# A change to a kernel

A Trainium2 kernel in Tile for eight cores. Each change is traced through the code before it is run; then its result is given, and at the end why.

## The inputs

From the reference program:

~~~python
D_MODEL = 1024
BATCH = 1
SEQ = 2048
DEPTH = 1
CTX_LEN = 256
GRID_W = 64
ATT_HEADS = 8
ATT_KV_HEADS = 2
ATT_GROUP = ATT_HEADS // ATT_KV_HEADS
ATT_HEAD_DIM = 64
ATT_WIDTH = ATT_HEADS * ATT_HEAD_DIM
ATT_KV_WIDTH = ATT_KV_HEADS * ATT_HEAD_DIM
AXIS_DIM = ATT_HEAD_DIM // 2
ROPE_THETA = 10000.0
Q_BLOCK = 128
HG_HEADS = 4
HG_HEAD_DIM = 128
HG_WIDTH = HG_HEADS * HG_HEAD_DIM
MIX_WIDTH = ATT_WIDTH + HG_WIDTH
CHUNK = 64
D_FF = ((8 * D_MODEL // 3 + 255) // 256) * 256
EPS = 1e-6
IN_SIZES = (ATT_WIDTH, ATT_KV_WIDTH, ATT_KV_WIDTH, HG_WIDTH, HG_WIDTH, HG_WIDTH, HG_WIDTH, HG_WIDTH)
IN_COLS = sum(IN_SIZES)
IN_SPLIT_IDX = tuple(int(v) for v in np.cumsum(IN_SIZES)[:-1])
kernel_name = "hymba_gqa_hgrn2_prefix_dit_block"
_drawn_inputs = setup_float32
def setup_float32(seed: int = 0) -> dict:
    key = jax.random.key(0)
    ks = jax.random.split(key, 17)
    nrm = lambda k, shape, s: jax.random.normal(k, shape, jnp.float32) * s
    return {
        "x": nrm(ks[0], (BATCH, SEQ, D_MODEL), 1.0),
        "c": nrm(ks[1], (BATCH, D_MODEL), 1.0),
        "ctx": nrm(ks[2], (BATCH, CTX_LEN, D_MODEL), 1.0),
        "c_ctx": nrm(ks[3], (D_MODEL,), 1.0),
        "w_mod": nrm(ks[4], (DEPTH, D_MODEL, 6 * D_MODEL), 0.5 * D_MODEL ** -0.5),
        "b_mod": nrm(ks[5], (DEPTH, 6 * D_MODEL), 0.02),
        "g_norm1": 1.0 + nrm(ks[6], (DEPTH, D_MODEL), 0.02),
        "w_in": nrm(ks[7], (DEPTH, D_MODEL, IN_COLS), D_MODEL ** -0.5),
        "g_q": 1.0 + nrm(ks[8], (DEPTH, ATT_HEAD_DIM), 0.02),
        "g_k": 1.0 + nrm(ks[9], (DEPTH, ATT_HEAD_DIM), 0.02),
        "lb_raw": nrm(ks[10], (DEPTH + 1, 2, HG_WIDTH), 0.5),
        "g_hg": 1.0 + nrm(ks[11], (DEPTH, HG_HEAD_DIM), 0.02),
        "w_out": nrm(ks[12], (DEPTH, MIX_WIDTH, D_MODEL), MIX_WIDTH ** -0.5),
        "g_norm2": 1.0 + nrm(ks[13], (DEPTH, D_MODEL), 0.02),
        "w_gu": nrm(ks[14], (DEPTH, D_MODEL, 2 * D_FF), D_MODEL ** -0.5),
        "w_down": nrm(ks[15], (DEPTH, D_FF, D_MODEL), D_FF ** -0.5),
        "g_final": 1.0 + nrm(ks[16], (D_MODEL,), 0.02),
    }
def setup_float32(seed=0):
    import zlib
    import numpy as np
    out = dict(_drawn_inputs(seed))
    spreads = {}
    factors = {'ctx': 8.0,
     'c_ctx': 7.014,
     'g_norm1': 8.0,
     'g_q': 8.0,
     'g_k': 8.0,
     'lb_raw': 8.0,
     'g_hg': 8.0,
     'g_norm2': 8.0,
     'g_final': 2.861}
    for name, (base, spread) in spreads.items():
        noise = np.random.default_rng([zlib.crc32(name.encode()), seed]).standard_normal(out[name].shape)
        drawn = base * np.exp(spread * noise) if base else spread * noise
        out[name] = __import__('jax').numpy.asarray(drawn.astype(out[name].dtype))
    for name, factor in factors.items():
        out[name] = (out[name] * factor).astype(out[name].dtype)
    return out
def setup_inputs():
    return {k: jnp.asarray(v).astype(jnp.bfloat16) for k, v in setup_float32(0).items()}
~~~

## The kernel

This version passes the check below. Parts that the changes do not touch are left out, as marked.

~~~python
import ml_dtypes
import numpy as np
import concourse.bass as bass
from concourse import mybir
from concourse.libnrt import CoreAddress, get_dma_mask_from_physical, logical_to_physical_core_id
F32 = mybir.dt.float32
BF = mybir.dt.bfloat16
U8 = mybir.dt.uint8
I32 = mybir.dt.int32
ALU = mybir.AluOpType
ACT = mybir.ActivationFunctionType
AX = mybir.AxisListType
# ... lines 13 to 29 left out
def _masks():
    s = np.arange(128)
    out = np.zeros((128, 7, 2, 64), np.uint8)
    for li in range(7):
        m = 1 << li
# ... lines 35 to 37 left out
        out[:, li, 0] = same(s, second) & (((s // m) % 2) == 0)[:, None]
        out[:, li, 1] = same(s, first) & (((s // m) % 2) == 1)[:, None]
    return out
def kernel(tc, ins, outs):
    nc = tc.nc
    out = outs[0]
    V, S, G, PE, SY = nc.vector, nc.scalar, nc.gpsimd, nc.tensor, nc.sync
# ... lines 45 to 50 left out
    ins = {k: v[tuple(slice(None) for _ in v.shape)] for k, v in ins.items()}
# ... lines 52 to 60 left out
    with es:
# ... lines 62 to 64 left out
        def psum_split(nbig, nsmall):
            if psum:
                psum.pop("cm").close()
            st = ExitStack()
            kw = dict(reuse_waits="tile") if psum else {}
            psum["cm"] = st
            n = "%d%d" % (nbig, nsmall)
            psum["b"] = st.enter_context(tc.psum_pool(name="psb" + n, bufs=nbig, **kw))
# ... lines 73 to 79 stand in the diff
            return pool.tile(shape, dt, name=name, tag=share.get(name, name))
        def big(shape=(128, 1024), dt=F32):
            return psum["b"].tile(list(shape), dt, name="big", tag="big")
        def small(shape=(128, 512), dt=F32):
            return psum["s"].tile(list(shape), dt, name="sm", tag="sm")
        def rsq(dst, src, n, tag, pool):
            xe = pool.tile([128, n], F32, name=tag + "xe", tag=tag + "xe")
            y = pool.tile([128, n], F32, name=tag + "y", tag=tag + "y")
            t = pool.tile([128, n], F32, name=tag + "t", tag=tag + "t")
            V.tensor_scalar(xe[:], src, EPS, None, op0=ALU.add)
            V.tensor_scalar(t[:].bitcast(I32), xe[:].bitcast(I32), 1, None, op0=ALU.logical_shift_right)
            V.tensor_scalar(y[:].bitcast(I32), t[:].bitcast(I32), -1.0, float(0x5F3759DF), op0=ALU.mult, op1=ALU.add)
            for it in range(2):
                V.tensor_tensor(t[:], y[:], y[:], op=ALU.mult)
                V.scalar_tensor_tensor(t[:], t[:], 0.5, xe[:], op0=ALU.mult, op1=ALU.mult)
                V.scalar_tensor_tensor(y[:] if it < 1 else dst, t[:], 1.5, y[:], op0=ALU.subtract, op1=ALU.mult)
        def dep(a, b, sync=False):
            kind = mybir.DependencyClass.Sync if sync else mybir.DependencyClass.NoSync
            tc.add_manual_dep(a.ins, b.ins.name, mybir.DependencyInfo(kind, mybir.DependencyReason.DATA), reason="order")
        def wchunk():
            return wp.tile([128, 4096], BF, name="w", tag="w")
        pp = es.enter_context(tc.sbuf_pool(name="pp", bufs=4))
        pa_cm = tc.sbuf_pool(name="pa", bufs=1)
        pa = pa_cm.__enter__()
# ... lines 104 to 106 left out
        ident = T([128, 128], BF, "identb")
        identb = ident
        S.dma_start(out=ident[:], in_=ident_d[:, :])
        wm = T([128, 8, 768], BF, "wm", pa)
        wmv = wmod_d.rearrange("(k p) c -> p k c", p=128)
        for i in range(4):
            SY.dma_start(out=wm[:, 2 * i:2 * i + 2, :], in_=wmv[:, 2 * i:2 * i + 2, :])
        xt = T([128, 2, 1024], BF, "xt")
        S.dma_start(out=xt[:], in_=x_d.rearrange("(t p) d -> p t d", p=128))
        pr = T([64, 128], BF, "pr", pa)
        G.dma_start(out=pr[0:6, :], in_=ins["b_mod"].rearrange("o (r p) -> (o r) p", p=128))
        G.dma_start(out=pr[6:14, :], in_=ins["g_norm1"].rearrange("o (r p) -> (o r) p", p=128))
        G.dma_start(out=pr[14:22, :], in_=ins["g_norm2"].rearrange("o (r p) -> (o r) p", p=128))
        G.dma_start(out=pr[22:38, :], in_=ins["lb_raw"].rearrange("l d (h p) -> (l d h) p", p=128))
        G.dma_start(out=pr[38:39, :], in_=ins["g_hg"])
        ct = T([128, 2, 1024], BF, "ct", pa)
        SY.dma_start(out=ct[:], in_=ctx_d.rearrange("(t p) d -> p t d", p=128))
# ... lines 124 to 129 left out
        G.dma_start(out=gqk[:, 0, :], in_=ins["g_q"].partition_broadcast(128))
        G.dma_start(out=gqk[:, 1, :], in_=ins["g_k"].partition_broadcast(128))
# ... lines 132 to 134 left out
        masks = T([128, 7, 2, 64], U8, "masks", pa)
# ... lines 136 to 138 left out
        def load(dst, src):
            d = SY.dma_start(out=dst, in_=src)
            if len(stream) >= 2:
                dep(d, stream[-2], True)
            elif gate_on[0] is not None:
                dep(d, gate_on[0], True)
            stream.append(d)
        def load_halves(dst, src, n):
            for a in range(0, n, n // 2):
                load(dst[:, a:a + n // 2], src[:, a:a + n // 2])
        wts = {}
        def load_in():
# ... lines 151 to 154 left out
            wts["q"] = win_chunk(0)
            wts["ff"] = win_chunk(1792)
            wts["fb"] = win_chunk(2304)
            wts["hq"] = win_chunk(768)
            load(masks[:], mask_d[:, :, :, :])
# ... lines 160 to 163 left out
            wts["ctx"] = wctx
            wts["hi"] = win_chunk(1280)
            wts["g"] = win_chunk(2816)
            load(gfin[:], ins["g_final"].rearrange("(o d) -> o d", o=1).partition_broadcast(128))
        def load_out():
            wo = [wchunk() for _ in range(2)]
            for hf in range(2):
                load(wo[0][64 * hf:64 * hf + 64, :].rearrange("p (j c) -> p j c", j=4),
                     wout_d[256 * hf:256 * hf + 256, :].rearrange("(j p) c -> p j c", p=64))
            load(wo[1][:].rearrange("p (j c) -> p j c", j=4),
                 wout_d[512:1024, :].rearrange("(j p) c -> p j c", p=128))
            wts["o"] = [w[:].rearrange("p (j c) -> p j c", j=4) for w in wo]
# ... lines 176 to 187 left out
        S.preload_act_table_set("silu_and_others")
# ... lines 189 to 199 left out
        for _ in range(22):
# ... lines 201 to 222 left out
        b2 = T([128, 9], F32, "b2", pa)
# ... lines 224 to 226 left out
        a2 = T([128, 9], F32, "a2", pa)
# ... lines 228 to 279 left out
        order = ExitStack()
        order.enter_context(tc.manual_schedule(engines={mybir.EngineType.PE}))
# ... lines 282 to 286 left out
        for t_ in (KM, KC):
# ... lines 288 to 291 left out
        for t_ in (VM, VC):
            G.memset(t_[:, :, 64:128], 1.0)
        def rope(dst, src, nh, qk, tt, rstd, tag):
            t1 = T([128, nh, 64], F32, tag + "t1", pa)
            t2 = T([128, nh, 2, 2, 16], F32, tag + "t2", pa)
# ... lines 297 to 309 left out
        def keys(nm):
# ... lines 311 to 315 left out
            kv = T([128, 2, 256], F32, "kv" + nm, pa)
            S.activation(kv[:], pk[:, :, 0:256], ACT.Copy)
            rk = T([128, 2, 2], F32, "rk" + nm, pa)
            sq = T([128, 2, 2, 64], F32, "ksq", pa)
# ... lines 320 to 336 left out
            def finish():
                pt = small((128, 256), BF)
                for tt in range(2):
                    PE.transpose(pt[:, tt * 128:(tt + 1) * 128], kr[:, tt, :], identb[:])
# ... lines 341 to 344 left out
        wq_v = wts["q"][:].rearrange("p (k c) -> p k c", k=8)
        QA = [[T([128, 4, 128], BF, "QA%d%d" % (g, tt)) for tt in range(2)] for g in range(2)]
        for tt in range(2):
            G.memset(QA[1][tt][0:64, :, :], 0.0)
            G.memset(QA[0][tt][64:128, :, :], 0.0)
        def queries(tt, pq, qsb):
            rq = T([128, 8], F32, "rq%d" % tt, pa)
            sq = T([128, 8, 64], F32, "qsq", pa)
            S.activation(sq[:], qsb[:, tt, :].rearrange("p (n d) -> p n d", n=8), ACT.Square, scale=0.125)
            V.tensor_reduce(rq[:], sq[:], axis=AX.X, op=ALU.add)
            rsq(rq[:], rq[:], 8, "q", pa)
            qp = T([128, 4, 2, 64], BF, "qp%d" % tt, pa)
            rope(qp[:].rearrange("p j g d -> p g j d"), qsb[:, tt, :], 8, 0, tt, rq[:], "q")
            def finish():
                pt = small((128, 4, 128), BF)
                for j in range(4):
                    PE.transpose(pt[:, j, :], qp[:, j].rearrange("p g d -> p (g d)"), identb[:])
                S.activation(QA[0][tt][0:64, :, :], pt[0:64, :, :], ACT.Copy)
                S.activation(QA[1][tt][64:128, :, :], pt[64:128, :, :], ACT.Copy)
            return finish
        qsb = T([128, 2, 512], F32, "qsb", pa)
        def q_proj(tt):
            pq = small((128, 512))
            for k in range(8):
                PE.matmul(pq[:], lhsT=hT["x"][:, k, tt * 128:(tt + 1) * 128], rhs=wq_v[:, k, :],
                          start=(k == 0), stop=(k == 7))
            S.activation(qsb[:, tt, :], pq[:], ACT.Copy)
            return queries(tt, pq, qsb)
        tanhs = []
        def chan_proj(w, done):
            wv = wts[w][:].rearrange("p (k c) -> p k c", k=8)
            for hp in range(2):
                p = small((128, 2, 256))
                for h in range(2):
                    c = (2 * hp + h) * 128
                    for k in range(8):
                        PE.matmul(p[:, h, :], lhsT=wv[:, k, c:c + 128], rhs=hT["x"][:, k, :],
                                  start=(k == 0), stop=(k == 7))
                        yield
                done(hp, p)
        FG = T([128, 8, 256], F32, "FG", pa)
        Kd = T([128, 8, 256], BF, "Kd", pa)
        def decay_proj(d):
            tf = T([128, 4, 256], F32, "tf", pa)
            def done(hp, p):
                tanhs.append(S.activation(tf[:, 2 * hp:2 * hp + 2, :], p[:], ACT.Tanh, scale=0.5))
                for h in (2 * hp, 2 * hp + 1):
                    u = d * 4 + h
                    S.activation(FG[:, u, :], tf[:, h, :], ACT.Identity, scale=b2[:, u:u + 1], bias=a2[:, u:u + 1])
                    G.tensor_scalar(Kd[:, u, :], tf[:, h, :], nb2[:, u:u + 1], b2[:, u:u + 1], op0=ALU.mult, op1=ALU.add)
            yield from chan_proj("ff" if d == 0 else "fb", done)
        sgt = T([128, 4, 256], BF, "sgt")
        Sc = T([128, 128], F32, "Sc", pa)
        gates = [T([128, 1024], BF, "gate%d" % gi) for gi in range(2)]
        ghg = T([128, 1], F32, "ghg")
        icx = T([128, 2, 128], BF, "icx", pa)
        tcx = T([128, 256], F32, "tcx", pa)
        Q0 = T([128, 4, 256], BF, "Q0", pa)
        VI = T([128, 2, 512], BF, "VI", pa)
        def ctx_proj():
            pf = small((128, 256))
            wctx = wts["ctx"]
            for k in range(8):
                PE.matmul(pf[:], lhsT=wctx[:, k, 0:128], rhs=hT["c"][:, k, :], start=(k == 0), stop=(k == 7))
                yield
            tanhs.append(S.activation(tcx[:], pf[:], ACT.Tanh, scale=0.5))
            pi = small((128, 2, 128))
            for tt in range(2):
                for k in range(8):
                    PE.matmul(pi[:, tt, :], lhsT=hT["c"][:, k, tt * 128:(tt + 1) * 128], rhs=wctx[:, k, 128:256],
                              start=(k == 0), stop=(k == 7))
                    yield
            S.activation(icx[:], pi[:], ACT.Copy)
        def gate_silu(dst, w):
            def done(hp, p):
                tanhs.append(S.activation(dst[:, 2 * hp:2 * hp + 2, :], p[:], ACT.Silu))
            yield from chan_proj(w, done)
        def val_proj():
            whi_v = wts["hi"][:].rearrange("p (k c) -> p k c", k=8)
            for tt in range(2):
                p = small((128, 512))
                for k in range(8):
                    PE.matmul(p[:], lhsT=hT["x"][:, k, tt * 128:(tt + 1) * 128], rhs=whi_v[:, k, :],
                              start=(k == 0), stop=(k == 7))
                    yield
                    yield
                S.activation(VI[:, tt, :], p[:], ACT.Copy)
        def gate_rows():
# ... lines 433 to 435 left out
            for gi in range(2):
                for hf in range(2):
                    p = small((128, 4, 128))
                    for k in range(4):
                        c = gi * 8 + hf * 4 + k
                        PE.matmul(p[:, k, :], lhsT=gcol[:, c:c + 1].to_broadcast([128, 128]), rhs=identb[:],
                                  start=True, stop=True)
                    S.activation(gates[gi][:, hf * 512:hf * 512 + 512], p[:].rearrange("p k c -> p (k c)"), ACT.Copy)
# ... lines 444 to 453 stand in the diff
            m = 1
            while m <= 128:
                n = 256 // (2 * m)
                tv = Tc[:].rearrange("p (n two) -> p n two", two=2)
                kv4 = kcx[:].rearrange("p d (n two m) -> p d n two m", two=2, m=m)
                G.tensor_tensor(kv4[:, 0, :, 0, :], kv4[:, 0, :, 0, :], tv[:, :, 1:2].to_broadcast([128, n, m]), op=ALU.mult)
                G.tensor_tensor(kv4[:, 1, :, 1, :], kv4[:, 1, :, 1, :], tv[:, :, 0:1].to_broadcast([128, n, m]), op=ALU.mult)
                if m < 128:
                    Tn = T([128, n], F32, "Tc%d" % m, pa)
                    G.tensor_tensor(Tn[:], tv[:, :, 0], tv[:, :, 1], op=ALU.mult)
                    Tc = Tn
# ... lines 465 to 477 stand in the diff
            S.activation(Sc[:], psc[:], ACT.Copy)
            yield
        c0 = 128.0 ** -0.5
        OS = T([128, 4, 256], F32, "OS")
        QS = T([128, 8, 256], BF, "QS")
        SR = T([128, 8, 128], BF, "SR")
# ... lines 484 to 561 stand in the diff
                for si in range(2):
                    PE.matmul(p[:, u, :], lhsT=KT[:, si, u, :], rhs=VI[:, si, h * 128:(h + 1) * 128],
# ... lines 564 to 571 stand in the diff
            yield
# ... lines 573 to 584 stand in the diff
            for d in range(2):
                V.tensor_copy(chain[d][:, 7 * d, :], Sc[:])
            for i in range(7):
                for a, b, d in ((i, i + 1, 0), (7 - i, 6 - i, 1)):
                    V.scalar_tensor_tensor(chain[d][:, b, :], chain[d][:, a, :], Dr[:, a:a + 1],
                                           RS[:, a, 0:128], op0=ALU.mult, op1=ALU.add)
            SI = T([128, 8, 128], BF, "SI", pa)
            V.tensor_scalar(chain[0][:], chain[0][:], flag[:, 0:1], None, op0=ALU.mult)
            lastg[0] = V.scalar_tensor_tensor(SI[:], chain[1][:], flag[:, 1:2], chain[0][:], op0=ALU.mult, op1=ALU.add)
            with tc.collective(replica_groups=GROUPS, shared_outs=[SR[:]], sems=1) as cc:
                inc = cc.remote_dma_broadcast_einops(SR[:], SI[:], remote_sem=cc.sems[0], rearrange="R P S F -> S P R F")
                cc.wait_inc(cc.sems[0], inc, acquire=[SR[:]])
            yield
        def keyK(kt, g, rows):
            if kt < 16:
                r, tt = kt // 2, kt % 2
                return KG[rows, r, g * 256 + tt * 128: g * 256 + tt * 128 + 128]
            return KC[rows, g, (kt - 16) * 128:(kt - 15) * 128]
        def keyV(kt, g):
            if kt < 16:
                r, tt = kt // 2, kt % 2
                return VG[:, r, tt * 192 + g * 64: tt * 192 + g * 64 + 128]
            return VC[:, kt - 16, g * 64: g * 64 + 128]
        attT = [T([128, 4, 128], BF, "attT%d" % tt) for tt in range(2)]
        half = (slice(0, 64), slice(64, 128))
        NZ = [T([128, 4, 128], BF, "NZ%d" % tt) for tt in range(2)]
        for tt in range(2):
            G.memset(NZ[tt][:], 0.0)
        mxs = {}
        def pass1_chunk(tt, j, c):
            p = big((128, 2, 512))
            for g in range(2):
                lq = QA[g][tt][half[g], j, :]
                if c < 4:
                    rk_ = KG[half[g], 2 * c:2 * c + 2, g * 256:(g + 1) * 256]
                    PE.matmul(p[:, g, :].rearrange("p (r t) -> p r t", r=2), lhsT=lq, rhs=rk_, start=True, stop=True)
                else:
                    PE.matmul(p[:, g, 0:256], lhsT=lq, rhs=KC[half[g], g, :], start=True, stop=True)
            V.tensor_reduce(mxs[tt, j][:, :, c:c + 1], p[:] if c < 4 else p[:, :, 0:256], axis=AX.X, op=ALU.max)
        def pass1_main(tt):
            for j in range(4):
                mxs[tt, j] = pp.tile([128, 2, 5], F32, name="mx", tag="mx")
                for c in range(4):
                    pass1_chunk(tt, j, c)
                    yield
        def pass1_end(tt):
            for j in range(4):
                pass1_chunk(tt, j, 4)
                for g in range(2):
                    col = 64 * (1 - g)
                    last = V.tensor_reduce(NZ[tt][:, j, col:col + 1], mxs[tt, j][:, g, :], axis=AX.X, op=ALU.max, negate=True)
                yield
            ps = small((128, 4, 128), BF)
            for j in range(4):
                dep(PE.transpose(ps[:, j, :], NZ[tt][:, j, :], identb[:]), last)
            S.activation(QA[0][tt][64:65, :, :], ps[64:65], ACT.Copy)
# ... lines 641 to 677 stand in the diff
            while gens:
                for g_ in list(gens):
                    try:
                        next(g_)
                    except StopIteration:
                        gens.remove(g_)
        def seq(*gens):
            for g_ in gens:
                yield from g_
        def every(n, g_):
            for _ in g_:
                for _ in range(n):
                    yield
        def step(g_, n):
            for _ in range(n):
                if next(g_, False) is False:
                    return
        q_finish = [q_proj(0), q_proj(1)]
        d0 = decay_proj(0)
        step(d0, 24)
# ... lines 698 to 705 left out
            cc.wait_inc(cc.sems[0], i1, acquire=[KG[:]])
            cc.wait_inc(cc.sems[1], i2, acquire=[VG[:]])
        step(d0, 100)
        trans1("c", 1)
        q_finish[0]()
        kc_finish = keys("c")
        run(decay_proj(1))
# ... lines 713 to 752 stand in the diff
                PE.matmul(p[:, i, :], lhsT=onesb[:], rhs=o2[:, i * 512:(i + 1) * 512], start=True, stop=True)
            rso = T([128, 1024], F32, "rso", pb)
            dep(S.activation(rso[:], p[:].rearrange("p i c -> p (i c)"), ACT.Ln, bias=epst[:]), pre[0])
            S.activation(rso[:], rso[:], ACT.Exp, scale=-0.5)
            V.tensor_tensor(rso[:], rso[:], OSf, op=ALU.mult)
            V.scalar_tensor_tensor(hgT[:].rearrange("p h t -> p (h t)"), rso[:], ghg[:],
                                   sgt[:].rearrange("p h t -> p (h t)"), op0=ALU.mult, op1=ALU.mult)
            yield
        x1 = T([128, 2, 1024], F32, "x1", pb)
        h2 = [T([128, 8, 128], BF, "h2%d" % tt, pb) for tt in range(2)]
        ms2 = T([128, 4], F32, "ms2", pb)
        wo_v = wts["o"]
        def post(tt):
            p = big((128, 2, 512))
# ... lines 767 to 776 stand in the diff
            S.activation(jk[:], x1[:, tt, :], ACT.Square, scale=1.0 / 32, accum_out=ms2[:, tt:tt + 1])
            rsq(ms2[:, tt:tt + 1], ms2[:, tt:tt + 1], 1, "n2", pb)
            xs2 = T([128, 1024], BF, "xs2%d" % tt, pb)
            V.tensor_scalar(xs2[:], x1[:, tt, :], ms2[:, tt:tt + 1], None, op0=ALU.mult)
            yield
            for kq in range(2):
                ps = small((128, 4, 128), BF)
                for k4 in range(4):
                    k = kq * 4 + k4
                    PE.transpose(ps[:, k4, :], xs2[:, k * 128:(k + 1) * 128], identb[:])
                for k4 in range(4):
                    k = kq * 4 + k4
                    if k4 % 2 == 0:
                        V.tensor_scalar(h2[tt][:, k, :], ps[:, k4, :], A2[:, k:k + 1], modv[:, 24 + k, 0:1],
                                        op0=ALU.mult, op1=ALU.add)
                    else:
                        S.activation(h2[tt][:, k, :], ps[:, k4, :], ACT.Identity,
                                     scale=A2[:, k:k + 1], bias=modv[:, 24 + k, 0:1])
            yield
# ... lines 796 to 802 stand in the diff
            p = big((128, 2, 2, 256))
            for f in range(2):
                for s in range(2):
                    for tt in tts:
                        for k in range(8):
                            PE.matmul(p[:, f, s, tt * 128:tt * 128 + 128], lhsT=wgu[i][:, k, s, f * 128:(f + 1) * 128],
                                      rhs=h2[tt][:, k, :], start=(k == 0), stop=(k == 7))
            ts_ = slice(tts[0] * 128, tts[-1] * 128 + 128)
# ... lines 811 to 821 stand in the diff
            gu(i, [0, 1])
        for i in range(6):
# ... lines 824 to 829 stand in the diff
            G.memset(og[:, tt], 0.0)
        sq_set = S.preload_act_table_set("sqrt_and_friends")
        dep(sq_set, silus[-1])
        out_v = out[0].rearrange("(r t p) d -> t p r d", t=2, p=128)
        pieces = ([slice(0, 128)], [slice(32 * i, 32 * i + 32) for i in range(4)])
        segs = (slice(0, 512), slice(512, 768), slice(768, 1024))
        with tc.collective(replica_groups=GROUPS, shared_outs=[og[:]], sems=5) as cc:
            for tt in range(2):
                y = T([128, 1024], F32, "y%d" % tt, pb)
                sh = T([128, 4], F32, "sh%d" % tt, pb)
                rstd = T([128, 2], F32, "rstd%d" % tt, pb)
                for si, sl in enumerate(segs):
                    p = (big((128, 512)) if si == 0 else small((128, 256)))
                    for k in range(22):
                        PE.matmul(p[:], lhsT=act[:, k, tt * 128:(tt + 1) * 128],
                                  rhs=wdn[k // 4][:, k % 4, sl], start=(k == 0), stop=(k == 21))
                    V.tensor_tensor(y[:, sl], p[:], x1[:, tt, sl], op=ALU.add)
                    jk = T([128, 1024], BF, "jk", pb)
                    dep(S.activation(jk[:, sl], y[:, sl], ACT.Square, scale=1.0 / 32, accum_out=sh[:, si:si + 1]), sq_set)
                    if si == 0:
                        G.tensor_tensor(y[:, sl], y[:, sl], gfin[:, sl], op=ALU.mult)
                    if si == 1:
                        V.scalar_tensor_tensor(sh[:, 3:4], sh[:, 0:1], EPS, sh[:, 1:2], op0=ALU.add, op1=ALU.add)
                dep(S.activation(rstd[:, 0:1], sh[:, 2:3], ACT.Sqrt, bias=sh[:, 3:4]), sq_set)
                V.reciprocal(rstd[:, 1:2], rstd[:, 0:1])
                dep(S.activation(ofin[:, tt, segs[0]], y[:, segs[0]], ACT.Copy, scale=rstd[:, 1:2]), sq_set)
                for sl in segs[1:]:
                    V.scalar_tensor_tensor(ofin[:, tt, sl], y[:, sl], rstd[:, 1:2], gfin[:, sl], op0=ALU.mult, op1=ALU.mult)
                for arm in tc.SwitchCoreId([mybir.EngineType.Pool], n=128):
                    rank = arm.logical % 8
                    first = logical_to_physical_core_id(arm.logical - rank, 0)
                    for i, rows in enumerate(pieces[tt]):
                        sem = cc.sems[i + tt]
                        if rank:
                            to = CoreAddress.from_physical(first)
                            cc.remote_dma(og[rows, tt, rank, :], ofin[rows, tt, :], remote_sem=sem, pid=to.pnc,
                                          routing_id=to.rid,
                                          dma_engine_mask=get_dma_mask_from_physical(int(arm) % 128, first))
                        else:
# ... lines 869 to 872 left out
                            cc.wait_inc(sem, total, acquire=[og[rows, tt]])
                SY.dma_start(out=out_v[tt][:, 0, :], in_=ofin[:, tt, :])
                for rows in pieces[tt]:
                    SY.dma_start(out=out_v[tt][rows, 1:8, :], in_=og[rows, tt, 1:8, :])
~~~

## The check

Each version is built for the chip and then run in the instruction-level simulator with its race detector on. The run must end, and the outputs must be finite and agree with the reference within bounds. A version can fail by a data race, a semaphore race, a deadlock, NaN or inf, wrong values, a read of memory that it has not written, or a refusal by the build. The simulator fills memory that was never written with NaN and refuses most reads of bytes that still belong to an earlier tile. Tile gives a tile its slot at its first write; tiles of one tag take their slots in the order in which the code first writes them, while other ready work may be reordered; a deadlock over slots is found when the kernel is built. The race detector takes semaphore waits and drains, with what follows from them, as order. Queue order serves between TensorE's matmuls and transposes, except in the row-tile case below; on another engine it does not order a compute instruction's write after an earlier compute instruction's read, whatever the distance. It also counts as data races, when nothing orders them, two engines on one PSUM bank and 32-partition quadrant, reads included; two matmuls from different row tiles of one tiling mode into one bank and quadrant; and two Pool instructions in which different Q7 cores both read or both write the same 16 partitions, the cores being counted from each operand's start partition. A wait on an engine's compute instruction covers its earlier compute instructions. Most reads of SBUF or PSUM bytes last written under another tensor's name are refused, padding included.

## Change 1, to the kernel above

~~~diff
--- before.py
+++ after.py
@@ -73,7 +73,7 @@
             psum["s"] = st.enter_context(tc.psum_pool(name="pss" + n, bufs=nsmall, **kw))
         psum_split(2, 4)
         es.callback(lambda: psum["cm"].close())
-        share = {"FG": "wm", "Am": "xsx", "Qd": "xsc", "KT": "ct", "chain0": "hTc", "chain1": "qsb", "Tl1": "tf",
+        share = {"FG": "wm", "Am": "xsx", "KT": "ct", "chain0": "hTc", "chain1": "qsb", "Tl1": "tf",
                  "SL": "qt1", "RS": "qt2", "SI": "qsq", "Tl2": "kvx", "VI": "junk", "Tl4": "ktmp", "tcx": "ropet",
                  "Tc0": "CG", "kcx": "kvc", "y0": "rso"}
         def T(shape, dt, name, pool=cst):
@@ -444,10 +444,10 @@
                     yield
             V.tensor_copy(ghg[:], pc[:, 38:39])
         ksel = T([128, 256], BF, "ksel", pa)
-        ktmp = T([128, 256], F32, "ktmp", pa)
         def ctx_chain():
+            ktmp = T([128, 256], F32, "ktmp", pa)
             Tc = T([128, 256], F32, "Tc0", pa)
-            G.tensor_scalar(Tc[:], tcx[:], b2[:, 8:9], a2[:, 8:9], op0=ALU.mult, op1=ALU.add)
+            dep(G.tensor_scalar(Tc[:], tcx[:], b2[:, 8:9], a2[:, 8:9], op0=ALU.mult, op1=ALU.add), lastg[0])
             kcx = T([128, 2, 256], F32, "kcx", pa)
             for d in range(2):
                 G.tensor_scalar(kcx[:, d, :], tcx[:], nb2[:, 8:9], b2[:, 8:9], op0=ALU.mult, op1=ALU.add)
@@ -465,13 +465,14 @@
                 m *= 2
             G.tensor_scalar(ktmp[:], kcx[:, 0, :], flag[:, 0:1], None, op0=ALU.mult)
             G.tensor_scalar(kcx[:, 1, :], kcx[:, 1, :], flag[:, 1:2], None, op0=ALU.mult)
-            G.tensor_tensor(ksel[:], kcx[:, 1, :], ktmp[:], op=ALU.add)
+            lastg[0] = G.tensor_tensor(ksel[:], kcx[:, 1, :], ktmp[:], op=ALU.add)
         def ctx_state():
             pt = small((128, 2, 128), BF)
             for tt in range(2):
                 PE.transpose(pt[:, tt, :], ksel[:, tt * 128:(tt + 1) * 128], identb[:])
             kct = T([128, 2, 128], BF, "kct", pa)
             S.activation(kct[:], pt[:], ACT.Copy)
+            yield
             psc = small((128, 128))
             for tt in range(2):
                 PE.matmul(psc[:], lhsT=kct[:, tt, :], rhs=icx[:, tt, :], start=(tt == 0), stop=(tt == 1))
@@ -484,78 +485,81 @@
         RS = T([128, 8, 130], BF, "RS", pa)
         lastg = [None]
         def recurrence():
-            Am = T([128, 4, 512], BF, "Am", pa)
-            Qd = T([128, 8, 256], BF, "Qd", pa)
-            p = big((128, 4, 2, 128))
-            for h in range(4):
-                for si in range(2):
-                    sl = slice(si * 128, si * 128 + 128)
-                    PE.matmul(p[:, h, si, :], lhsT=Kd[:, h, sl], rhs=Q0[:, h, sl], start=True, stop=False)
-                    PE.matmul(p[:, h, si, :], lhsT=Kd[:, 4 + h, sl], rhs=Q0[:, h, sl], start=False, stop=True)
-            for si in range(2):
-                V.tensor_tensor(Am[:, :, si * 384: si * 384 + 128], p[:, :, si, :],
-                                identb[:].unsqueeze(1).to_broadcast([128, 4, 128]), op=ALU.mult)
+            Am = T([128, 4, 4, 128], BF, "Am", pa)
+            Qd = QS
+            Tm = [FG[:].rearrange("p u n -> p (u n)")]
+            m = 1
+            while m <= 128:
+                Tn = T([128, 1024 // m], F32, "Tl%d" % m, pa)
+                t2 = Tm[-1].rearrange("p (b two) -> p b two", two=2)
+                G.tensor_tensor(Tn[:], t2[:, :, 0], t2[:, :, 1], op=ALU.mult)
+                Tm.append(Tn[:])
+                m *= 2
             for d in range(2):
                 G.tensor_tensor(Qd[:, 4 * d:4 * d + 4, :], Q0[:], FG[:, 4 * d:4 * d + 4, :], op=ALU.mult)
             yield
-            Tm = FG[:].rearrange("p u n -> p (u n)")
-            li, m = 0, 1
-            while m <= 128:
+            p = big((128, 2, 4, 128))
+            for si in range(2):
+                for h in range(4):
+                    sl = slice(si * 128, si * 128 + 128)
+                    PE.matmul(p[:, si, h, :], lhsT=Kd[:, h, sl], rhs=Q0[:, h, sl], start=True, stop=False)
+                    PE.matmul(p[:, si, h, :], lhsT=Kd[:, 4 + h, sl], rhs=Q0[:, h, sl], start=False, stop=True)
+            for si in range(2):
+                V.tensor_tensor(Am[:, 1 + si], p[:, si], identb[:].unsqueeze(1).to_broadcast([128, 4, 128]), op=ALU.mult)
+            yield
+            for li in range(8):
+                m = 1 << li
                 n = 128 // m
-                if m < 128:
-                    nb = 64 // m
-                    p = big((128, 2, 2, 4, 64))
-                    for d in range(2):
+                tv = Tm[li].rearrange("p (d b two) -> p d b two", d=2, two=2)
+                if m == 128:
+                    p = big((128, 2, 4, 128))
+                    for h in range(4):
+                        PE.matmul(p[:, 1, h, :], lhsT=Kd[:, h, 0:128], rhs=Qd[:, h, 128:256], start=True, stop=True)
+                        PE.matmul(p[:, 0, h, :], lhsT=Kd[:, 4 + h, 128:256], rhs=Qd[:, 4 + h, 0:128], start=True, stop=True)
+                    S.activation(Am[:, 0:4:3], p[:], ACT.Copy)
+                for d in range(2):
+                    if m < 128:
+                        nb = 64 // m
+                        p = small((128, 2, 4, 64))
                         for si in range(2):
                             for h in range(4):
                                 u = d * 4 + h
                                 qv = Qd[:, u, si * 128:si * 128 + 128].rearrange("p (b two m) -> p b two m", two=2, m=m)
-                                PE.matmul(p[:, d, si, h, :].rearrange("p (b m) -> p b m", m=m),
+                                PE.matmul(p[:, si, h, :].rearrange("p (b m) -> p b m", m=m),
                                           lhsT=Kd[:, u, si * 128:si * 128 + 128], rhs=qv[:, :, 1 - d, :],
                                           start=True, stop=True)
-                    if m >= 32:
-                        for d in range(2):
+                        if m >= 32:
                             for b in range(nb):
                                 rows = slice(b * 2 * m + d * m, b * 2 * m + d * m + m)
                                 cols = b * 2 * m + (1 - d) * m
-                                dst = Am[rows].rearrange("p h (sq t) -> p sq h t", sq=4)[:, 0:4:3, :, cols:cols + m]
-                                S.activation(dst, p[rows, d, :, :, b * m:b * m + m], ACT.Copy)
-                    for d in range(2 if m < 32 else 0):
-                        for si in range(2):
-                            av = Am[:, :, si * 384: si * 384 + 128].rearrange("p h (b two m) -> p h b two m", two=2, m=m)
-                            mv = masks[:, li, d, :].rearrange("p (b m) -> p b m", m=m).unsqueeze(1).to_broadcast([128, 4, nb, m])
-                            V.copy_predicated(av[:, :, :, 1 - d, :], mv,
-                                              p[:, d, si, :, :].rearrange("p h (b m) -> p h b m", m=m))
-                else:
-                    p = big((128, 4, 2, 128))
-                    for h in range(4):
-                        PE.matmul(p[:, h, 0, :], lhsT=Kd[:, h, 0:128], rhs=Qd[:, h, 128:256], start=True, stop=True)
-                        PE.matmul(p[:, h, 1, :], lhsT=Kd[:, 4 + h, 128:256], rhs=Qd[:, 4 + h, 0:128], start=True, stop=True)
-                    S.activation(Am[:, :, 128:384].rearrange("p h (s t) -> p h s t", s=2), p[:], ACT.Copy)
-                tv = Tm.rearrange("p (d b two) -> p d b two", d=2, two=2)
-                for d in range(2):
+                                S.activation(Am[rows, 1:3, :, cols:cols + m], p[rows, :, :, b * m:b * m + m], ACT.Copy)
+                        else:
+                            av = Am[:, 1:3].rearrange("p s h (b two m) -> p (s h) b two m", two=2, m=m)
+                            mv = masks[:, li, d, :].rearrange("p (b m) -> p b m", m=m).unsqueeze(1).to_broadcast([128, 8, nb, m])
+                            V.copy_predicated(av[:, :, :, 1 - d, :], mv, p[:].rearrange("p s h (b m) -> p (s h) b m", m=m))
                     qv = Qd[:, 4 * d:4 * d + 4, :].rearrange("p u (b two m) -> p (u b) two m", two=2, m=m)
                     kv = Kd[:, 4 * d:4 * d + 4, :].rearrange("p u (b two m) -> p (u b) two m", two=2, m=m)
                     sh = [128, 4 * n, m]
+                    lastg[0] = G.tensor_tensor(kv[:, :, d, :], kv[:, :, d, :],
+                                               tv[:, d, :, 1 - d:2 - d].to_broadcast(sh), op=ALU.mult)
                     qe = V if d == 0 else G
                     lq_ = qe.tensor_tensor(qv[:, :, 1 - d, :], qv[:, :, 1 - d, :],
                                            tv[:, d, :, d:d + 1].to_broadcast(sh), op=ALU.mult)
-                    lastv = lq_ if d == 0 else lastv
-                    lastg[0] = G.tensor_tensor(kv[:, :, d, :], kv[:, :, d, :],
-                                               tv[:, d, :, 1 - d:2 - d].to_broadcast(sh), op=ALU.mult)
-                Tn = T([128, 8 * n], F32, "Tl%d" % (m), pa)
-                t2 = Tm.rearrange("p (b two) -> p b two", two=2)
-                G.tensor_tensor(Tn[:], t2[:, :, 0], t2[:, :, 1], op=ALU.mult)
-                Tm = Tn[:]
-                li += 1
-                m *= 2
-                yield
+                    if d == 0:
+                        lastv = lq_
+                    else:
+                        lastg[0] = lq_
+                    if d == 1 or m < 128:
+                        yield
+            ctx_chain()
+            yield
             KT = T([128, 2, 8, 128], BF, "KT", pa)
             for si in range(2):
                 pt = small((128, 8, 128), BF)
                 for u in range(8):
                     PE.transpose(pt[:, u, :], Kd[:, u, si * 128:si * 128 + 128], identb[:])
                 S.activation(KT[:, si], pt[:], ACT.Copy)
+                yield
             p = big((128, 8, 128))
             for u in range(8):
                 h = u % 4
@@ -564,8 +568,8 @@
                               start=(si == 0), stop=(si == 1))
             SL = T([128, 8, 130], BF, "SL", pa)
             S.activation(SL[:, :, 0:128], p[:], ACT.Copy)
-            dep(V.tensor_copy(SL[:, :, 128:129], Tm.unsqueeze(2)), lastv)
-            V.tensor_tensor(SL[:, :, 129:130], Tm.unsqueeze(2), SL[:, :, 128:129], op=ALU.subtract)
+            dep(V.tensor_copy(SL[:, :, 128:129], Tm[-1].unsqueeze(2)), lastv)
+            V.tensor_tensor(SL[:, :, 129:130], Tm[-1].unsqueeze(2), SL[:, :, 128:129], op=ALU.subtract)
             with tc.collective(replica_groups=GROUPS, shared_outs=[RS[:]], sems=1) as cc:
                 inc = cc.remote_dma_broadcast_einops(RS[:], SL[:], remote_sem=cc.sems[0], rearrange="R P S F -> S P R F")
                 cc.wait_inc(cc.sems[0], inc, acquire=[RS[:]])
@@ -573,12 +577,11 @@
             p = big((128, 4, 256))
             for h in range(4):
                 for si in range(2):
-                    PE.matmul(p[:, h, :], lhsT=VI[:, si, h * 128:(h + 1) * 128], rhs=Am[:, h, si * 256:si * 256 + 256],
-                              start=(si == 0), stop=(si == 1))
+                    PE.matmul(p[:, h, :].rearrange("p (s t) -> p s t", s=2), lhsT=VI[:, si, h * 128:(h + 1) * 128],
+                              rhs=Am[:, 1 - si:4 - si:2, h, :], start=(si == 0), stop=(si == 1))
             S.activation(OS[:], p[:], ACT.Copy, scale=c0)
-            V.tensor_copy(QS[:], Qd[:])
+            yield
         def states():
-            yield
             chain = [T([128, 8, 128], F32, "chain%d" % d, pa) for d in range(2)]
             Dr = T([128, 8], F32, "Dr", pa)
             V.tensor_tensor(Dr[:].unsqueeze(2), RS[:, :, 128:129], RS[:, :, 129:130], op=ALU.add)
@@ -641,37 +644,46 @@
             S.activation(QA[1][tt][0:1, :, :], ps[0:1], ACT.Copy)
             yield
         pre = []
-        marks = {}
-        def pass2(tt, g):
-            if not pre:
-                pre.append(S.preload_act_table_set("natural_log_exp_and_others"))
-                for t_ in tanhs:
-                    dep(pre[0], t_)
-            rows = slice(0, 128)
-            rq_ = QA[g][tt][rows, :, :]
-            po = small((128, 512))
-            prev = None
-            for kp in range(9):
-                p = big((128, 2, 512))
+        pos = T([128, 512], F32, "pos")
+        exps = []
+        def attend(units):
+            pre.append(S.preload_act_table_set("natural_log_exp_and_others"))
+            for t_ in tanhs:
+                dep(pre[0], t_)
+            pend, po = None, None
+            def weigh():
+                nonlocal po
+                tt, g, kp, pt_ = pend
+                if kp == 0:
+                    po = small((128, 512))
                 for i in range(2):
-                    marks[tt, g, kp] = PE.matmul(p[:, i, :], lhsT=keyK(2 * kp + i, g, rows), rhs=rq_, start=True, stop=True)
-                pt_ = pp.tile([128, 2, 512], BF, name="P", tag="P")
-                dep(S.activation(pt_[:], p[:], ACT.Exp, scale=0.125), pre[0])
-                if prev is not None:
+                    kt = 2 * kp + i
+                    PE.matmul(po[:], lhsT=keyV(kt, g), rhs=pt_[:, i, :], start=(kt == 0), stop=(kt == 17))
+                if kp == 8:
+                    rec_ = pp.tile([128, 512], F32, name="rec", tag="tg")
+                    oth = half[1 - g]
+                    if tt == 0:
+                        S.activation(pos[:], po[:], ACT.Copy)
+                        S.activation(rec_[half[g], :], pos[oth, :], ACT.Ln)
+                    else:
+                        S.activation(rec_[half[g], :], po[oth, :], ACT.Ln)
+                        V.tensor_copy(pos[half[g], :], po[half[g], :])
+                    exps.append(S.activation(rec_[half[g], :], rec_[half[g], :], ACT.Exp, scale=-1.0))
+                    V.tensor_tensor(attT[tt][half[g], :, :].rearrange("p j t -> p (j t)"),
+                                    pos[half[g], :], rec_[half[g], :], op=ALU.mult)
+            for tt, g in units:
+                rq_ = QA[g][tt][:]
+                for kp in range(9):
+                    p = big((128, 2, 512))
                     for i in range(2):
-                        kt = 2 * (kp - 1) + i
-                        PE.matmul(po[:], lhsT=keyV(kt, g), rhs=prev[:, i, :], start=(kt == 0), stop=False)
-                prev = pt_
-                yield
-            for i in range(2):
-                kt = 16 + i
-                PE.matmul(po[:], lhsT=keyV(kt, g), rhs=prev[:, i, :], start=False, stop=(kt == 17))
-            rec = pp.tile([128, 512], F32, name="rec", tag="tg")
-            oth = half[1 - g]
-            dep(S.activation(rec[half[g], :], po[oth, :], ACT.Ln), pre[0])
-            S.activation(rec[half[g], :], rec[half[g], :], ACT.Exp, scale=-1.0)
-            V.tensor_tensor(attT[tt][half[g], :, :].rearrange("p j t -> p (j t)"),
-                            po[half[g], :], rec[half[g], :], op=ALU.mult)
+                        PE.matmul(p[:, i, :], lhsT=keyK(2 * kp + i, g, slice(0, 128)), rhs=rq_, start=True, stop=True)
+                    pt_ = pp.tile([128, 2, 512], BF, name="P", tag="P")
+                    dep(S.activation(pt_[:], p[:], ACT.Exp, scale=0.125), pre[0])
+                    yield
+                    if pend is not None:
+                        weigh()
+                    pend = (tt, g, kp, pt_)
+            weigh()
             yield
         def run(*gens):
             gens = list(gens)
@@ -713,40 +725,46 @@
         rec = seq(recurrence(), ctx_state(), states())
         def fill():
             yield from gate_silu(Q0, "hq")
+            next(rec)
             q_finish[1]()
             kc_finish()
             yield from ctx_proj()
-            ctx_chain()
-            next(rec)
             yield from val_proj()
             yield from gate_silu(sgt, "g")
             yield from gate_rows()
         fl = fill()
-        for p1 in (pass1_main(0), pass1_end(0)):
-            for _ in p1:
-                step(fl, 6)
+        for u, _ in enumerate(seq(pass1_main(0), pass1_end(0))):
+            step(fl, 6 if u < 10 else 5)
+            if u >= 9 and u % 5 != 4:
+                next(rec)
         step(fl, 1000)
-        order.close()
         psum_split(3, 2)
-        run(seq(pass2(0, 0), pass2(0, 1)), every(2, rec), seq(pass1_main(1), pass1_end(1)))
+        att = attend([(0, 0), (0, 1), (1, 0), (1, 1)])
+        p1 = seq(pass1_main(1), pass1_end(1))
+        for i in range(18):
+            next(att)
+            step(p1, 2 if i % 4 == 1 else 1)
+            if i % 5 != 4:
+                step(rec, 1)
+        step(rec, 100)
         load_out()
         wgu = [load_gu(i) for i in range(11)]
         wdn = [load_dn(i) for i in range(6)]
         for j in range(8):
-            dep(V.tensor_tensor(wts["o"][j // 4][:, j % 4, :], wts["o"][j // 4][:, j % 4, :], gates[0][:], op=ALU.mult),
-                lastg[0])
+            lastg[0] = G.tensor_tensor(wts["o"][j // 4][:, j % 4, :], wts["o"][j // 4][:, j % 4, :], gates[0][:], op=ALU.mult)
         pa_cm.__exit__(None, None, None)
         pb = es.enter_context(tc.sbuf_pool(name="pb", bufs=1, reuse_waits="tile"))
         hgT = T([128, 4, 256], BF, "hgT", pb)
         def readout():
             p = big((128, 4, 256))
             for h in range(4):
-                dep(PE.matmul(p[:, h, :], lhsT=SR[:, h, :], rhs=QS[:, h, :], start=True, stop=False), marks[1, 1, 0])
+                PE.matmul(p[:, h, :], lhsT=SR[:, h, :], rhs=QS[:, h, :], start=True, stop=False)
                 PE.matmul(p[:, h, :], lhsT=SR[:, 4 + h, :], rhs=QS[:, 4 + h, :], start=False, stop=True)
             V.scalar_tensor_tensor(OS[:], p[:], c0, OS[:], op0=ALU.mult, op1=ALU.add)
             o2 = T([128, 1024], BF, "o2", pb)
             OSf = OS[:].rearrange("p h t -> p (h t)")
-            S.activation(o2[:], OSf, ACT.Square)
+            V.tensor_tensor(o2[:], OSf, OSf, op=ALU.mult)
+            yield
             yield
             p = big((128, 2, 512))
             for i in range(2):
@@ -767,10 +785,10 @@
             for hf in range(2):
                 for k in range(8):
                     lt = hgT[:, k, tt * 128:(tt + 1) * 128] if k < 4 else attT[tt][:, k - 4, :]
-                    mm = PE.matmul(p[:, hf, :], lhsT=lt, rhs=wo_v[1 if k < 4 else 0][:, k % 4, hf * 512:(hf + 1) * 512],
+                    PE.matmul(p[:, hf, :], lhsT=lt, rhs=wo_v[1 if k < 4 else 0][:, k % 4, hf * 512:(hf + 1) * 512],
                               start=(k == 0), stop=(k == 7))
-                    if tt == 0:
-                        dep(mm, marks[1, 1, 6])
+                    if k % 4 == 3 and tt == 0:
+                        yield
                 sl = slice(hf * 512, hf * 512 + 512)
                 V.tensor_tensor(x1[:, tt, sl], p[:, hf, :], xt[:, tt, sl], op=ALU.add)
             jk = T([128, 1024], BF, "jk", pb)
@@ -796,7 +814,6 @@
         def pause(n):
             for _ in range(n):
                 yield
-        run(seq(pass2(1, 0), pass2(1, 1)), seq(pause(12), readout(), pause(4), post(0)))
         act = T([128, 22, 256], BF, "act", pb)
         silus = []
         def gu(i, tts):
@@ -811,11 +828,20 @@
             n = 128 * len(tts)
             tg = pp.tile([128, 2, 256], F32, name="tg", tag="tg")
             silus.append(S.activation(tg[:, :, 0:n], p[:, :, 0, ts_], ACT.Silu))
+            dep(silus[-1], exps[-1])
             V.tensor_tensor(act[:, 2 * i:2 * i + 2, ts_], tg[:, :, 0:n], p[:, :, 1, ts_], op=ALU.mult)
-        run(post(1))
+        side = seq(pause(3), readout(), pause(3), post(0))
+        for i in range(18):
+            next(att)
+            step(side, 1)
+        step(side, 100)
+        next(att)
+        post1 = post(1)
+        next(post1)
         NE = 3
         for i in range(NE):
             gu(i, [0])
+        step(post1, 100)
         for i in range(NE):
             gu(i, [1])
         for i in range(NE, 11):
@@ -824,6 +850,7 @@
             n = 4 if i < 5 else 2
             for k in range(n):
                 V.tensor_tensor(wdn[i][:, k, :], wdn[i][:, k, :], gates[1][:], op=ALU.mult)
+        order.close()
         ofin = T([128, 2, 1024], BF, "ofin", pb)
         og = T([128, 2, 8, 1024], BF, "og", pb)
         for tt in range(2):
~~~

### Trace

1. Hunks in order.
 - `share`: "Qd" leaves tag xsc.
 - `ktmp = T(...)` moves into `ctx_chain`, its first G op gets a dep on `lastg[0]`, and `lastg[0]` is set at `ksel`.
 - `ctx_state` gains a yield.
 - `recurrence`: Am becomes [128,4,4,128]; `Qd = QS`; all Tl tiles are built first; levels use `small((128,2,4,64))` per d; `ctx_chain()` is called here; KT yields.
 - SL reads `Tm[-1]`. OS matmul reads Am by a strided slice. The QS copy goes, and so does the first yield of `states`.
 - `pass2` becomes `attend`, with new tile `pos` [128,512] F32 and list `exps`; `marks` goes.
 - The driver loops change, `order.close()` moves late, and wo scaling moves to G.
 - `readout`: o2 is made on V. `post` yields inside tt 0. Silu gets a dep on `exps[-1]`.

2. Tag ktmp carries Tl4 (256 F32) and ktmp (256 F32). Does moving ktmp break the tag order? Tl4 is now written first, in the opening `while`. It is read for Tl8 and at li=3. ktmp is written in `ctx_chain`, coded after li=7. Tl4's last reader comes before ktmp's first write, so there is no cycle.
 - Tl1 (1024 F32) takes tf after `run(decay_proj(1))`, and Tl2 (512) takes kvx, the same size.
 - `kcx` on kvc and `tcx` on ropet come after keys and rope calls coded earlier.
 - `Tc0` on CG rests partly on left-out lines.

3. `lastg` is bound after `def ctx_chain`. Can `dep(..., lastg[0])` meet None? The call sits after the level loop, which sets `lastg[0] = G.tensor_tensor(kv...)`. Both ends are G, forward in code. That closes it.

4. Level indices. Tm[0]=FG (2048), Tm[1]=Tl1 (1024), Tm[7]=Tl64 (16), Tm[8]=Tl128 (8).
 - li=0: m=1, n=128, tv is [128,2,512,2], `sh` = [128,512,1]. These match kv's (u b) = 4·128.
 - li=4: m=16, n=8, tv from Tl8 (128) gives b=32 = 4·8.
 - li=7: n=1, Tl64 gives b=4.
 Each level uses the product the old code held at that point. `Tm[-1]` is Tl128, [128,8]; unsqueezed, it fits SL[:, :, 128:129].

5. Splitting by d: does d=0's update spoil d=1's matmul? d=0 touches Kd and Qd units 0..3, d=1 reads units 4..7. For m=128 both matmul sets precede either update. The initial diagonal reads Kd and Q0 before any level writes Kd; Qd is QS, separate from Q0. No corruption.

6. Am layout. The diagonals go to Am[:,1] and Am[:,2]. At li=7, p[:,1] (keys 0, queries 1) goes to `Am[:, 0:4:3]` index 3 and p[:,0] (keys 1, queries 0) to index 0. The consumer uses `Am[:, 1 - si:4 - si:2, h, :]`.
 - si=0 gives 1,3: key block 0 with queries 0 then 1.
 - si=1 gives 0,2: key block 1 with queries 0 then 1.
 All four blocks are written before the read, and the order is right.

7. Copies. `small((128,2,4,64))` is 512 F32, 2 KiB, one bank.
 - `av` merges s and h (strides 512 and 128, 4·128=512) into 8; mask and data are [128,8,nb,m].
 - For m=32, rows start at 0,32,64,96; for m=64, at 0 or 64. Output is [m,2,4,m] on both sides.
 - The diagonal accumulates start=True then start=False back to back per h, so the bank-wide bit clear that the Trainium skill's PSUM page describes hits only finished groups.

8. Who writes QS before `readout`? `G.tensor_tensor(Qd[...], Q0, FG)` covers all eight units, and the levels finish through li=7. The removed copy took the same final values. QS is in the cst pool, so it outlives pa.

9. Driver counts. `seq(pass1_main(0), pass1_end(0))` yields 16+5=21. Fill: Q0 takes 32 yields, so `next(rec)` falls at fill step 33, in u=5, after both Silu writes of Q0. `kc_finish` follows before u=16 reads KC. In the loop rec advances at u=10..13, 15..18, 20: nine, ten in all, ending at li=3 d=1. By the end of `step(fl, 1000)` VI, icx, sgt and gates are complete.
 - Loop two gives rec 15 steps: li 4..6 (6), li=7, ctx_chain, KT twice, SL with the first collective, OS, two of ctx_state, states. VI is first read in SL, icx in ctx_state; both are already written.
 - `step(rec, 100)` ends it before `pa_cm.__exit__`.

10. p1 needs 21 nexts. Steps are 18 plus one extra at i=1,5,9,13,17, making 23. So NZ and QA for tt=1 are coded before the 19th `next(att)`, which is `attend`'s first read of QA[g][1].

11. `attend` by hand. next 1 emits score 0, next 2 score 1, next 3 weighs 0 and emits score 2. Next n weighs n-3 and emits n-1. Three P tiles live out of four. Next 36 weighs 33 and emits 35; next 37 weighs 34 and 35 and yields. The driver makes 18+18+1 calls, so every score is weighed and attT is complete before `next(post1)`. Post(0) reads only attT[0]: unit (0,1) ends with weigh 17, at call 20, while `side` pauses three steps, reads out, pauses again, then posts. That order holds.

12. Is there a deadlock, now that PE keeps code order through attend and post? The small pool has two slots: po holds one for nine weighs, and rec, ps or ctx_state hold the other, each read within its unit. The next po comes after the old po's reads are coded.
 - The big pool has three: post(0)'s p is held over four yields while scores use the other two, each freed by its Exp. Slots come from free ones, not by rotation.
 - Exp n needs the P slot freed by weigh n-4, earlier on PE than score n. No wait points backward.
 - `side` needs 3+3+3+6=15 yields of 18.

13. Does readout's SR wait stall PE into a cycle? SR's collective needs SI, from RS and Sc, all coded before readout on every core, so PE reaches readout only after the instructions feeding it. No loop is printed.

14. `pos`: for tt=0 S writes all 128 rows before Ln and V read them; for tt=1 V writes half[g] and V reads half[g]. `pos[half[g]]` and `rec_[half[g]]` start in the same quadrant, so the Trainium skill's VectorE warning on differing quadrants does not apply. For tt=1, S reads po[oth] and V po[half[g]], in different quadrants; Tile also serializes engines on one bank.

15. Activation tables. The Ln lost its dep on `pre[0]`, but it reads po, or for tt=0 `pos` copied from po, and po is fed by Exps that carry it. Silu waits on `exps[-1]`, the last unit's Exp. rso's Ln and Exp precede Silu through hgT, post(0), h2[0]. The set order holds.

16. Others. G scaling of wo is SBUF only. `marks` has no printed user left. cst grows by 2 KiB for pos; Am keeps its bytes and the Tl tags are unchanged. The pool total cannot be formed.

17. The riskiest new access is the in-order PE with post(0)'s p held among the scores, closed by three big slots taken from a free pool and by Exp freeing each score. Next is the new Am block order, closed by `1 - si:4 - si:2`. No printed fault was found; the remainder is space and the left-out tags. The forecast is a pass.

Verdict before the run: it passes the check (chance of passing: 77 in 100).

### Result

The version passed the check.

## Why change 1 passed

A near version read memory that it had not written, or went out of bounds:

~~~text
concourse.bass_interp.WorkerFailure: Worker process crashed during simulation: 1 (exit code 1), 2 (exit code 1), 3 (exit code 1), 4 (exit code 1), 5 (exit code 1), 6 (exit code 1), 7 (exit code 1), 8 (exit code 1)
Worker 1 raised RuntimeError: Attempt to read data for sbuf tensor attT1_452 (id: 92) accessed memory that's partially uninitialized
(The other workers' errors are in this exception's `raised`, and on stderr.)
~~~

From that version to this one:

~~~diff
--- before.py
+++ after.py
@@ -832,5 +832,5 @@
             V.tensor_tensor(act[:, 2 * i:2 * i + 2, ts_], tg[:, :, 0:n], p[:, :, 1, ts_], op=ALU.mult)
         side = seq(pause(3), readout(), pause(3), post(0))
-        for i in range(17):
+        for i in range(18):
             next(att)
             step(side, 1)
~~~

What the near version broke is the count of `next(att)` calls, which matters because `attend` is a generator and emits only what the driver asks for.

The four units give 36 scores, numbered 0 to 35. Call n, up to 36, emits score n-1 and, from n = 3, weighs n-3. Call 36 therefore leaves weighs 34 and 35 unemitted. Call 37 emits both, the last through the `weigh()` after the loop.

Weigh 35 is kp 8 of unit (1, 1). Only there does `if kp == 8:` write the `half[1]` rows of `attT[1]`. The driver makes 18 calls beside `p1`, 18 beside `side` (`for i in range(18):`) and one bare `next(att)`. That is 37, all before `next(post1)` emits the matmuls that read `attT[1]`.

The near version had `range(17)`, so 36 calls. Rows 64 to 127 of `attT[1]` then have no writer in the program, while rows 0 to 63 come from weigh 26 at call 29. This matches the message, "attT1_452 ... partially uninitialized". Python emits the missing instructions nowhere, and no semaphore can supply an absent writer. The generator code gives the count; the stated check gives the refusal of unwritten memory.

On a chip. No chip run of this version is shown, and a pass in the simulator leaves that open.

The trace in hindsight. The forecast was right. Step 11 decided it: 18+18+1 calls, and call 37 weighs 34 and 35 before `next(post1)`. Step 17 instead ranked PE order and the `Am` blocks as riskiest; the near run shows that one call too few is also enough to break it.

Step 11 is false in "Three P tiles live out of four": after call n only scores n-2 and n-1 are still unweighed in code order, so two. The bound of four holds all the more.

Steps 2 and 16 rested partly on left-out lines, for `Tc0` on CG and for the space total. The pass settles for this build and simulation that tags, space, PE order and slots held.

To carry over. When a change drives a software-pipelined generator by counted `next` calls, count its yields, including the trailing drain, against the driver's calls, and check that the last call precedes the first reader of what the drain writes.
